# A change to a kernel

A Trainium2 kernel in raw Bass. Each change is traced through the code before it is run; then its result is given, and at the end why.

## The inputs

From the reference program:

~~~python
D_MODEL = 1024
BATCH = 1
SEQ = 256
DEPTH = 2
A_HEADS = 16
A_KV_HEADS = 4
A_HEAD_DIM = 64
A_REP = A_HEADS // A_KV_HEADS
IDX_HEADS = 8
IDX_DIM = 64
IDX_TOPK_MAX = 256
Q_BLOCK = 128
A_Q = A_HEADS * A_HEAD_DIM
A_KV = A_KV_HEADS * A_HEAD_DIM
A_IN = A_Q + 2 * A_KV + IDX_HEADS * IDX_DIM + IDX_DIM + IDX_HEADS
A_SPLITS = (A_Q, A_Q + A_KV, A_Q + 2 * A_KV, A_Q + 2 * A_KV + IDX_HEADS * IDX_DIM,
            A_Q + 2 * A_KV + IDX_HEADS * IDX_DIM + IDX_DIM)
B_HEADS = 4
B_DK = D_MODEL // 2 // B_HEADS
B_DV = D_MODEL // B_HEADS
B_GATE_RANK = 16
B_GATE_TAU = 16.0
B_CHUNK = 64
B_QK = B_HEADS * B_DK
B_V = B_HEADS * B_DV
B_IN = 2 * B_QK + 2 * B_V + B_GATE_RANK
B_SPLITS = (B_QK, 2 * B_QK, 2 * B_QK + B_V, 2 * B_QK + 2 * B_V)
D_FF = 4 * D_MODEL
ROPE_THETA = 500000.0
ROT_DIM = A_HEAD_DIM // 4
LN_EPS = 1e-5
RMS_EPS = 1e-6
DN_ALPHA = (2 * DEPTH) ** 0.25
DN_BETA = (8 * DEPTH) ** -0.25
N_A_LAYERS = (DEPTH + 1) // 2
N_B_LAYERS = DEPTH // 2
N_MIXERS = 2
def setup_inputs(seed=0):
    out = dict(first_inputs(seed))
    for name, value in second_inputs(seed + 1).items():
        if name != "x":
            out[name + "_2"] = value
    return out
def setup_inputs(seed=0):
    import zlib
    import numpy as np
    out = dict(_drawn_inputs(seed))
    spreads = {}
    factors = {'b_b_a': 7.078,
     'b_g_norm': 8.0,
     'mla_q_norm_2': 8.0,
     'mla_kv_norm_2': 8.0,
     'hgrn_lb_logits_2': 8.0,
     'hgrn_out_norm_2': 5.923}
    for name, (base, spread) in spreads.items():
        noise = np.random.default_rng([zlib.crc32(name.encode()), seed]).standard_normal(out[name].shape)
        drawn = base * np.exp(spread * noise) if base else spread * noise
        out[name] = __import__('jax').numpy.asarray(drawn.astype(out[name].dtype))
    for name, factor in factors.items():
        out[name] = (out[name] * factor).astype(out[name].dtype)
    return out
~~~

## The kernel

This version passes the check below. Parts that the changes do not touch are left out, as marked.

~~~python
from contextlib import ExitStack
import numpy as np
import concourse.bass as bass
from concourse import mybir
from concourse.alu_op_type import AluOpType as ALU
F32 = mybir.dt.float32
F32R = mybir.dt.float32r
I32 = mybir.dt.int32
ACT = mybir.ActivationFunctionType
AX_X = mybir.AxisListType.X
P = 128
SEQ = 256
TT = SEQ // P
D = 1024
KD = D // P
# ... lines 16 to 19 left out
DFF = 4 * D
# ... lines 21 to 29 left out
B_RANK = 16
# ... lines 31 to 33 left out
RING = 5
# ... lines 35 to 37 left out
FG = 256
MLP_GROUPS = DFF // FG
FFN_GROUPS = DFF2 // FG
# ... lines 41 to 56 left out
def build(nc, t, out):
    with ExitStack() as ctx:
        def sb(name, shape, dt=F32):
            return ctx.enter_context(nc.sbuf_tensor(name, shape, dt))
        class Semaphores(dict):
            def __missing__(self, name):
                self[name] = ctx.enter_context(nc.semaphore(name))
                return self[name]
        s = Semaphores()
# ... lines 66 to 73 stand in the diff
        raw = nc.alloc_sbuf_tensor_at("raw", [P, RING, CH], F32, offset=lo_home)
        lnw = sb("lnw", [P, 2, D])
        buf_home, buf = [], []
        for i in range(8):
            buf_home.append(nc.sbuf_base)
            buf.append(sb(f"buf{i}", [P, 2048]))
        hh = nc.alloc_sbuf_tensor_at("hh", [P, 4, 512], F32R, offset=buf_home[3])
        hl = nc.alloc_sbuf_tensor_at("hl", [P, 4, 512], F32R, offset=buf_home[6])
        ident = sb("ident", [P, P])
# ... lines 83 to 95 left out
        lbv = sb("lbv", [P, 5, 8])
        masks = sb("masks", [P, 8, P])
        alowT = sb("alowT", [B_RANK, SEQ])
        def bank(b, n=512):
            return ps[:, b, 0:n]
        def banks(b, n):
            return ps[:, b : b + n, :].rearrange("p b c -> p (b c)")
# ... lines 103 to 110 stand in the diff
            return w.rearrange("(k p) c -> p k c", p=P)[:, k0 : k0 + kn, c0 : c0 + cn]
        def square_chunks(name, w, c0=0):
            for q in range(4):
# ... lines 114 to 122 left out
        def mlp_chunks(layer):
            up, down = t["mlp_w_up"][layer], t["mlp_w_down"][layer]
# ... lines 125 to 170 left out
        (T_X0, T_DSA, T_X1, T_X2, T_GLA, T_X3, T_X4, T_MLA, T_X5, T_X6, T_X7, T_HGRN, T_X8, T_X9) = range(14)
# ... lines 172 to 175 left out
        def _(sp):
            for tt in range(TT):
                sp.dma_start(x[:, tt, :], t["x"][0, tt * P : (tt + 1) * P, :]).then_inc(s[f"x_landed{tt}"], 16)
            for n in range(N_CHUNKS):
                src, k, cols = source[n]
                if n >= RING:
                    sp.wait_ge(s["w_done"], n - RING + 1)
                dst = raw[:, n % RING, 0 : k * cols].rearrange("p (k c) -> p k c", k=k)
                sp.dma_start(dst, src).then_inc(s[f"raw_landed{n % RING}"], 16)
# ... lines 185 to 220 left out
        q4 = [half(0, 0).rearrange("p (h n) -> p h n", h=4), half(0, 1).rearrange("p (h n) -> p h n", h=4)]
        k4 = [half(1, 0).rearrange("p (h n) -> p h n", h=4), half(1, 1).rearrange("p (h n) -> p h n", h=4)]
        g4 = [half(2, 0).rearrange("p (h n) -> p h n", h=4), half(2, 1).rearrange("p (h n) -> p h n", h=4)]
        expo = [half(3, 0), half(3, 1)]
        decayed = [half(7, 0), half(7, 1)]
        wa2 = buf[4][0:B_RANK, 1536:2048]
# ... lines 227 to 237 left out
        staged = work
# ... lines 239 to 250 left out
        def _(pool):
# ... lines 252 to 316 left out
            for b in range(TT):
                pool.wait_ge(s["index_added"], (2, 6)[b])
                g.affine_select(out=work[:, b, 0, :], in_=score[:, b, :], compare_op=ALU.is_ge, fill=NOT_CAUSAL,
                                base=b * P, pattern=[[-1, SEQ]], channel_multiplier=1).then_inc(s["score_masked"], 1)
# ... lines 321 to 323 left out
            for b in range(TT):
                pool.wait_ge(s["chosen"], b + 1)
                g.affine_select(out=bias[:, b, :], in_=work[:, b, 1, :], compare_op=ALU.is_ge, fill=MASKED,
                                base=b * P, pattern=[[-1, SEQ]], channel_multiplier=1).then_inc(s["bias_done"], 1)
# ... lines 328 to 336 left out
            g.tensor_copy(masks[:, 7, :], ident[:, :]).then_inc(s["masks_done"], 1)
            pool.wait_ge(s["src_ready"], ready(T_DSA, 1))
            pool.dma_start(wa2, t["b_w_a2"][0]).then_inc(s["wa2_landed"], 16)
# ... lines 340 to 364 left out
            pool.wait_ge(s["src_ready"], ready(T_X7, 1))
# ... lines 366 to 372 left out
        def _(pe):
            mm = nc.tensor.matmul
            def three(o, a, b, start, stop):
                mm(o, a[0], b[0], start=start, stop=False)
                mm(o, a[1], b[0], start=False, stop=False)
                return mm(o, a[0], b[1], start=False, stop=stop)
            def weights(n, k, cols):
                slot = n % RING
                return [w[:, slot, 0 : k * cols].rearrange("p (k c) -> p k c", k=k) for w in (whi, wlo)]
            def take(n):
                pe.wait_ge(s["lo_done"], n + 1)
# ... lines 384 to 393 left out
            def operand_ready(j, tt, hf, part):
                pe.wait_ge(s["turn_lo" if part else "turn_hi"], 4 * j + 2 * tt + hf + 1)
            def by_rows(n, k, cols, k0, total_k, outs, src=(xh, xl)):
                take(n)
                rows(n, k, cols, k0, total_k, outs, src).then_inc(s["w_done"], 1)
# ... lines 399 to 412 left out
            def to_norm(j, downs, slots, ready):
                def part(q, tt, c):
# ... lines 415 to 432 left out
            def by_tile(j, src, n0, done, half, j_next, side=None):
                def part(q, c):
# ... lines 435 to 455 left out
            def rows_chunk(j, n, tt, o, at=None, within=None):
                w = weights(n, KD, FG)
                for step, (part, w_part) in enumerate(((0, 0), (0, 1), (1, 0))):
                    for kk in range(KD):
                        if step != 1 and kk % (KD // 2) == 0:
                            operand_ready(j, tt, kk // (KD // 2), part)
                        last = mm(o, (xh, xl)[part][:, kk, P * tt : P * tt + P], w[w_part][:, kk, :],
                                  start=(step == 0 and kk == 0), stop=(step == 2 and kk == KD - 1))
                    if step == at:
                        within()
                return last
            def turn_rows(b, i):
# ... lines 468 to 474 stand in the diff
                out = lambda i, tt: ps[:, i + 2 * tt, 0:256]
                take(n)
                rows_chunk(j, n, 0, out(0, 0)).then_inc(s["rows_done"], 1)
                take(n + 1)
# ... lines 479 to 502 stand in the diff
                    pe.wait_ge(s["ident_done"], 1)
                for hf in range(2):
# ... lines 505 to 510 left out
            def down(n, slot, start):
                w = weights(n, 2, D)
                for f in range(2):
                    for tt, cs, o in wide(0):
                        a = [v[:, slot, 256 * f + P * tt : 256 * f + P * tt + P] for v in (hh, hl)]
                        last = three(o, a, [v[:, f, cs] for v in w], start and f == 0, False)
                last.then_inc(s["w_done"], 1)
            def mlp(layer):
                up = lambda g: first[f"up{layer}.{g}"]
                dn = lambda g: first[f"down{layer}.{g}"]
# ... lines 521 to 528 stand in the diff
                    pe.wait_ge(s["h_lo"], hcount(layer, 0, g) + 1)
                    take(dn(g))
                    down(dn(g), g % 3, g == 0)
                for g in range(MLP_GROUPS - HOLD + 1, MLP_GROUPS):
                    hidden(g)
                held = range(MLP_GROUPS - HOLD, MLP_GROUPS)
                to_norm((T_X2, T_X4)[layer], [dn(g) for g in held], [g % 3 for g in held], [hcount(layer, 0, g) + 1 for g in held])
            def ffn(layer):
                gn_, un, dn = (lambda g, c=c: first[f"{c}{layer}.{g}"] for c in "gud")
                first_two((T_X5, T_X8)[layer], gn_(0))
                pe.wait_ge(s["p_landed"], 16 * (layer + 1))
                for tt in range(TT):
                    for q in range(2):
                        last = nc.tensor.transpose(ps[:, 0, 256 * q + P * tt : 256 * q + P * tt + P], ptok[:, tt, P * q : P * q + P], ident[:, :])
# ... lines 543 to 551 stand in the diff
                    take(dn(g))
                    if g == 0:
                        pe.wait_ge(s["p_lo"], layer + 1)
                    down(dn(g), g % 3, g == 0)
                for g in range(FFN_GROUPS - HOLD + 1, FFN_GROUPS):
                    pe.wait_ge(s["h_lo"], hcount(layer, 1, g - 2) + 1)
# ... lines 558 to 600 left out
            def decay_steps(c, steps):
                w = int(c == 2)
                F = decayed[w].rearrange("p (h n) -> p h n", h=4)
                for n_step in steps:
                    pe.wait_ge(s[f"operands{c}"], max(n_step, 1))
                    if n_step >= 2 or (n_step == 1 and c > 0):
                        pe.wait_ge(s[f"picked{c}"], max(n_step - 1, 1))
                    b0 = step_bank(c, n_step)
                    for h in range(4):
                        if n_step == 8:
                            last = mm(ps[:, b0, P * h : P * h + P], k4[w][:, h, 0:P], F[:, h, P:SEQ], start=True, stop=True)
                            continue
                        for tt in range(TT):
                            keys = k4[w][:, h, P * tt : P * tt + P]
                            if n_step == 0:
                                o = ps[:, b0 + h // 2, 256 * (h % 2) + P * tt : 256 * (h % 2) + P * tt + P]
                                last = mm(o, keys, q4[w][:, h, P * tt : P * tt + P], start=True, stop=True)
                            else:
                                m = LEVELS[8 - n_step]
                                o = ps[:, b0, 64 * (2 * h + tt) : 64 * (2 * h + tt) + 64].rearrange("p (b n) -> p b n", n=m)
                                last = mm(o, keys, F[:, h, P * tt : P * tt + P].rearrange("p (b e n) -> p b e n", e=2, n=m)[:, :, 1, :],
                                          start=True, stop=True)
                    last.then_inc(s[f"step_done{c}"], 1)
# ... lines 624 to 650 left out
            nc.tensor.transpose(ps[:, 4, 0:V_ROWS], vrow[:, :], ident[0:V_ROWS, 0:V_ROWS]).then_inc(s["vrow_turned"], 1)
# ... lines 652 to 700 left out
            take(n)
            w = weights(n, KD, B_RANK)
            for part, (w_part, x_part) in enumerate(((0, 0), (1, 0), (0, 1))):
                for kk in range(KD):
                    last = mm(ps[0:B_RANK, 0, 0:SEQ], w[w_part][:, kk, :], (xh, xl)[x_part][:, kk, :],
# ... lines 706 to 723 stand in the diff
            pe.wait_ge(s["v_out"], 4)
            for q in range(4):
                square(first["gla_r"], 0, q, q + 1)
                decay_steps(0, GLA_STEPS[q + 4])
# ... lines 728 to 797 left out
            def mla_scores(o, b, h, n):
                mm(o, qnT[:, h, b * P : b * P + P], knT[:, h, 0:n], start=True, stop=False)
                return mm(o, qrT[:, h // 2, b * P : b * P + P], krT[:, h % 2, 0:n], start=False, stop=True)
            attention(1, ATT_UNITS[1], mla_scores, lambda kt, h: vM[:, kt, P * h : P * h + P], P)
# ... lines 802 to 824 stand in the diff
                    decay_steps(c, HGRN_STEPS[q][c])
            pe.wait_ge(s["v_out"], 8)
            for q in range(4):
                square(first["hgrn_gate"], 0, q, q + 1)
                for c in (1, 2):
                    decay_steps(c, HGRN_STEPS[q + 4][c])
# ... lines 831 to 836 left out
        def _(act):
# ... lines 838 to 844 left out
            def hi_part(n):
                slot, w = n % RING, width[n]
                act.wait_ge(s[f"raw_landed{slot}"], 16 * (n // RING + 1))
                if n >= RING:
                    act.wait_ge(s["w_done"], n - RING + 1)
                a.activation(whi[:, slot, 0:w], raw[:, slot, 0:w], ACT.Copy).then_inc(s["hi_done"], 1)
            def ahead(n):
                while n_hi[0] <= min(n + LEAD, N_CHUNKS - 1):
                    hi_part(n_hi[0])
                    n_hi[0] += 1
            def turned_tile(j, tt):
                for hf in range(2):
                    u = 2 * tt + hf
                    act.wait_ge(s["turned"], 4 * j + u + 1)
                    a.activation(xh[:, 4 * hf : 4 * hf + 4, P * tt : P * tt + P],
                                 bank(4 + u).rearrange("p (k n) -> p k n", k=4), ACT.Copy).then_inc(s["turn_hi"], 1)
# ... lines 861 to 870 left out
            def rows_copy(j, n_last, i, tt):
# ... lines 872 to 875 left out
                a.activation(staged[:, i, tt, :], ps[:, i + 2 * tt, 0:256], ACT.Copy).then_inc(s["rows_out"], 1)
# ... lines 877 to 887 left out
            def mlp(layer):
                up = lambda g: first[f"up{layer}.{g}"]
                j = (T_X1, T_X3)[layer]
                for g in range(MLP_GROUPS):
                    slot = g % 3
                    r = buf[slot // 2][:, 512 * (slot % 2) : 512 * (slot % 2) + 512]
                    if g > 0:
# ... lines 895 to 905 stand in the diff
                        ahead(up(g) + 1)
                for g in range(MLP_GROUPS - HOLD, MLP_GROUPS - 1):
                    ahead(first[f"down{layer}.{g}"])
            def ffn(layer):
                gn_, un = (lambda g, c=c: first[f"{c}{layer}.{g}"] for c in "gu")
                j = (T_X5, T_X8)[layer]
                for g in range(FFN_GROUPS):
                    sl = g % 2
                    sig = buf[1][:, 512 * sl : 512 * sl + 512]
                    prod = buf[1][:, 1024 + 512 * sl : 1536 + 512 * sl]
                    if g == 0:
# ... lines 917 to 924 stand in the diff
                        act.wait_ge(s["p_turned"], layer + 1)
                        a.activation(hh[:, P_SLOT, :], bank(0), ACT.Copy).then_inc(s["p_hi"], 1)
                    ahead(un(g))
                    act.wait_ge(s["h_prod"], FFN_GROUPS * layer + g + 1)
                    a.activation(hh[:, g % 3, :], prod, ACT.Copy).then_inc(s["h_hi"], 1)
                    if 1 <= g <= FFN_GROUPS - HOLD:
# ... lines 931 to 933 left out
            def attention(kind, units):
# ... lines 935 to 944 left out
                def copies(u):
                    b, g = units[u]
                    act.wait_ge(s["probs_turned"], base + u + 1)
                    if b == 0:
                        a.activation(probT[:, u % 2, 0:256], ps[:, 4, 0:256], ACT.Copy).then_inc(s["probT_act"], 1)
                    else:
                        a.activation(probT[:, u % 2, 0:512], bank(4), ACT.Copy).then_inc(s["probT_act"], 1)
# ... lines 952 to 967 left out
            def ple(layer, j):
# ... lines 969 to 971 left out
                for u in range(4):
# ... lines 973 to 978 left out
                    a.activation(side[:, u // 2, 512 * (u % 2) : 512 * (u % 2) + 512], bank(4 + u), ACT.Copy).then_inc(s["side_out"], 1)
# ... lines 980 to 983 left out
                for u in range(4):
# ... lines 985 to 990 left out
                    a.activation(y[:, u // 2, 512 * (u % 2) : 512 * (u % 2) + 512], bank(u), ACT.Sigmoid).then_inc(s["sig_done"], 1)
            turned(T_X0)
            ahead(0)
            for w, (sn, cs) in enumerate(((sinA, cosA), (sinM, cosM))):
                act.wait_ge(s["angle_done"], w + 1)
                a.activation(sn[:, :, :], cs[:, :, :], ACT.Sin)
                a.activation(cs[:, :, :], cs[:, :, :], ACT.Sin, scale=0.5).then_inc(s["sines_done"], 1)
# ... lines 998 to 1003 left out
            for c in range(2):
                a.activation(kvi[:, 0, 512 * c : 512 * c + 512], bank(c), ACT.Copy).then_inc(s["kvi_act"], 1)
            ahead(first["dsa_small"])
            act.wait_ge(s["w_done"], first["dsa_small"] + 1)
            for tt in range(TT):
                a.activation(ikw[:, tt, :], bank(4 + tt, A_SMALL), ACT.Copy).then_inc(s["small_out"], 1)
            ahead(first["dsa_q"] + 1)
            for tt in range(TT):
                act.wait_ge(s["index_turned"], tt + 1)
                a.activation(iqT[:, :, P * tt : P * tt + P], bank(6 + tt).rearrange("p (k n) -> p k n", k=4), ACT.Copy).then_inc(s["indexT_done"], 1)
# ... lines 1014 to 1017 left out
            for u, (b, hs) in enumerate(INDEX_UNITS):
# ... lines 1019 to 1021 left out
                a.activation(relu_s[:, u % 4, :], bank(4 + u % 4), ACT.Relu, scale=float(A_HD**-0.5)).then_inc(s["index_relu"], 1)
# ... lines 1023 to 1025 left out
            for u in range(4):
                a.activation(qtok[:, u // 2, 512 * (u % 2) : 512 * (u % 2) + 512], bank(u), ACT.Copy).then_inc(s["q_out"], 1)
# ... lines 1028 to 1034 left out
            for u in range(4):
# ... lines 1036 to 1039 left out
                a.activation(qT[:, 4 * hf : 4 * hf + 4, P * tt : P * tt + P], bank((6 if tt == 0 else 4) + hf).rearrange("p (k n) -> p k n", k=4),
                             ACT.Copy).then_inc(s["qT_done"], 1)
# ... lines 1042 to 1044 left out
            turned_tile(T_DSA, 1)
            normed(0, first["dsa_o"] + 3, T_X1)
            mlp(0)
# ... lines 1048 to 1055 stand in the diff
            act.wait_ge(s["w_done"], first["gla_low"] + 1)
            a.activation(alowT[:, :], ps[0:B_RANK, 0, 0:SEQ], ACT.Copy).then_inc(s["lowT_done"], 1)
            act.wait_ge(s["rows_turned"], 2 * ROWS_AT[T_X2] + 2)
            projected(1)
            ahead(first["gla_q"] + 1)
            act.wait_ge(s["gates"], 1)
# ... lines 1062 to 1064 left out
            step(last)
            step(a.activation(expo[1], expo[0], ACT.Abs))
            step(a.activation(expo[1], expo[1], ACT.Exp, scale=-1.0))
# ... lines 1068 to 1075 stand in the diff
            a.activation(expo[0][:, 0:1008], expo[0][:, 0:1008], ACT.Exp, scale=1.0 / 16.0).then_inc(s["gate_exps"], 1)
            for q in range(4):
                ahead(first["gla_v"] + q)
            act.wait_ge(s["w_done"], first["gla_v"] + 4)
            for u in range(4):
                a.activation(vtok[:, u // 2, 512 * (u % 2) : 512 * (u % 2) + 512], bank(u), ACT.Copy).then_inc(s["v_out"], 1)
# ... lines 1082 to 1084 left out
            for u in range(4):
                a.activation(gate[:, u // 2, 512 * (u % 2) : 512 * (u % 2) + 512], bank(u), ACT.Silu).then_inc(s["r_out"], 1)
# ... lines 1087 to 1106 left out
            for tt in range(TT):
                a.activation(krtok[:, tt, :], bank(2 + tt, M_ROPE), ACT.Copy).then_inc(s["kr_out"], 1)
            for tt in range(TT):
                act.wait_ge(s["latT_full"], tt + 1)
                a.activation(xh[:, 0:4, P * tt : P * tt + P], lat[:, tt, :].rearrange("p (k n) -> p k n", k=4), ACT.Copy).then_inc(s["latT_hi"], 1)
            for c in range(2):
# ... lines 1113 to 1115 left out
                for u in range(2):
                    a.activation(qnT[:, 4 * c + 2 * u : 4 * c + 2 * u + 2, :].rearrange("p h n -> p (h n)"), bank(u), ACT.Copy).then_inc(s["qn_out"], 1)
            for c in range(2):
# ... lines 1119 to 1121 left out
                for u in range(2):
                    a.activation(knT[:, 4 * c + 2 * u : 4 * c + 2 * u + 2, :].rearrange("p h n -> p (h n)"), bank(u), ACT.Copy).then_inc(s["kn_out"], 1)
# ... lines 1124 to 1129 left out
            for tt in range(TT):
                act.wait_ge(s["qr_turned"], tt + 1)
                a.activation(qrT[:, :, P * tt : P * tt + P], bank(4 + tt).rearrange("p (k n) -> p k n", k=4), ACT.Copy).then_inc(s["qrT_done"], 1)
# ... lines 1133 to 1140 left out
            turned_tile(T_X7, 0)
            ahead(first["hgrn_f0"] - 2)
            turned_tile(T_X7, 1)
            ahead(first["hgrn_f0"] - 1)
            for w in range(2):
# ... lines 1146 to 1160 stand in the diff
            for u in range(4):
                a.activation(vtok[:, u // 2, 512 * (u % 2) : 512 * (u % 2) + 512], bank(u), ACT.Copy).then_inc(s["v_out"], 1)
            for q in range(4):
                ahead(first["hgrn_gate"] + q)
            act.wait_ge(s["w_done"], first["hgrn_gate"] + 4)
            for u in range(4):
                a.activation(gate[:, u // 2, 512 * (u % 2) : 512 * (u % 2) + 512], bank(u), ACT.Silu).then_inc(s["r_out"], 1)
# ... lines 1168 to 1176 left out
        def _(dve):
# ... lines 1178 to 1184 left out
            def lo_part(n):
                slot, w = n % RING, width[n]
                dve.wait_ge(s["hi_done"], n + 1)
                v.tensor_tensor(wlo[:, slot, 0:w], raw[:, slot, 0:w], whi[:, slot, 0:w].bitcast(F32), ALU.subtract).then_inc(s["lo_done"], 1)
            def ahead(n):
                while n_lo[0] <= min(n + LEAD, N_CHUNKS - 1):
                    lo_part(n_lo[0])
                    n_lo[0] += 1
# ... lines 1193 to 1211 left out
            def layer_norm(i, n_last, j):
# ... lines 1213 to 1218 left out
                def normal(tt):
# ... lines 1220 to 1222 left out
                    v.tensor_scalar(nm, ysum[:, tt, 0:1], ysum[:, tt, 1:2], -1.0 / D, ALU.add, ALU.mult).then_inc(s["mean_done"], 1)
                    dve.wait_ge(s["mean_done"], TT * i + tt + 1)
                    for cs in halves:
                        v.scalar_tensor_tensor(x[:, tt, cs], y[:, tt, cs], nm, lnw[:, 0, cs], ALU.add, ALU.mult).then_inc(s["gained"], 1)
# ... lines 1227 to 1236 left out
                    for c, cs in enumerate(halves):
                        dve.wait_ge(s["gained"], 4 * i + 2 * tt + c + 1)
                        v.scalar_tensor_tensor(x[:, tt, cs], x[:, tt, cs], r, lnw[:, 1, cs], ALU.mult, ALU.add).then_inc(s["src_ready"], 1)
# ... lines 1240 to 1256 left out
                        ahead(n_last + 1 + q)
                    turned(j, 1)
                    ahead(n_last + 3)
# ... lines 1260 to 1265 stand in the diff
            def mlp(layer):
                up = lambda g: first[f"up{layer}.{g}"]
                for g in range(MLP_GROUPS):
# ... lines 1269 to 1277 stand in the diff
                    if 1 <= g <= MLP_GROUPS - HOLD:
                        ahead(up(g) + 1)
                for g in range(MLP_GROUPS - HOLD, MLP_GROUPS - 1):
                    ahead(first[f"down{layer}.{g}"])
            def ffn(layer):
                gn_, un = (lambda g, c=c: first[f"{c}{layer}.{g}"] for c in "gu")
                for g in range(FFN_GROUPS):
                    sl = g % 2
# ... lines 1286 to 1301 stand in the diff
                        ahead(un(g) + 1)
                for g in range(FFN_GROUPS - HOLD, FFN_GROUPS - 1):
                    ahead(first[f"d{layer}.{g}"])
            def attention(kind, units, bias_of, scale, heads, meanwhile=None):
# ... lines 1306 to 1308 left out
                def prepare(u):
# ... lines 1310 to 1315 left out
                    dst = logit[:, u % 2, 0 : 4 * n].rearrange("p (h n) -> p h n", h=4)
                    bb = bias_of(b)[:, 0:n].unsqueeze(1).broadcast_to([P, 4, n])
                    v.scalar_tensor_tensor(dst, src, scale, bb, ALU.mult, ALU.add).then_inc(s["logit_read"], 1)
                    dve.wait_ge(s["logit_read"], base + u + 1)
                    v.tensor_reduce(negmax[:, u % 2, :], dst, AX_X, ALU.max, negate=True).then_inc(s["negmax"], 1)
# ... lines 1321 to 1344 left out
            def tree(w, op):
                for m in (2, 4, 8, 16, 32, 64):
                    pair = (expo[1] if w == 0 and m == 2 and op == ALU.add else block_decays(w, m // 2)).rearrange("p (b e) -> p b e", e=2)
# ... lines 1348 to 1351 left out
            def advance(c, n_step):
# ... lines 1353 to 1355 left out
                if m < 64:
                    nb = 512 // m
                    keys, queries = (ap.rearrange("p (b e n) -> p b e n", e=2, n=m) for ap in (K, F))
                    by = decays.rearrange("p (b e) -> p b e", e=2)
                    moved = ((keys[:, :, 0, :], by[:, :, 1:2].broadcast_to([P, nb, m])), (queries[:, :, 1, :], by[:, :, 0:1].broadcast_to([P, nb, m])))
                else:
                    keys, queries = (ap.rearrange("p (h t e n) -> p h t e n", t=TT, e=2, n=m) for ap in (K, F))
# ... lines 1363 to 1367 left out
            def pick(c, n_step):
# ... lines 1369 to 1384 left out
                queries = own.rearrange("p h t (b e n) -> p (h t) b e n", e=2, n=m)[:, :, :, 1, :]
                mk = masks[:, 7 - n_step, :].rearrange("p (b e n) -> p b e n", e=2, n=m)[:, :, 1, :].bitcast(I32)
                src = ps[:, b0, :].rearrange("p (g b n) -> p g b n", g=8, n=m)
                v.copy_predicated(queries, mk.unsqueeze(1).broadcast_to([P, 8, P // (2 * m), m]), src).then_inc(s[f"picked{c}"], 1)
            def decay_steps(c, steps):
                for n_step in steps:
                    if 1 <= n_step < 8:
                        advance(c, n_step)
                    pick(c, n_step)
# ... lines 1394 to 1500 left out
            attention(0, ATT_UNITS[0], lambda b: bias[:, b, :], float(A_HD**-0.5), A_HEADS,
                      lambda u: ahead(first["dsa_o"] + min(u - 2, 1)))
            output_operand(T_DSA)
            layer_norm(0, first["dsa_o"] + 3, T_X1)
# ... lines 1505 to 1511 stand in the diff
            v_logs = tree(0, ALU.add)
# ... lines 1513 to 1519 stand in the diff
            for q in range(4):
                ahead(first["gla_v"] + q)
                decay_steps(0, GLA_STEPS[q])
            for q in range(4):
                ahead(first["gla_r"] + q)
                decay_steps(0, GLA_STEPS[q + 4])
# ... lines 1526 to 1546 left out
            for tt in range(TT):
                dve.wait_ge(s["latT_hi"], tt + 1)
                dve.wait_ge(s["latT_full"], tt + 1)
                v.tensor_tensor(xl[:, 0:4, P * tt : P * tt + P], lat[:, tt, :].rearrange("p (k n) -> p k n", k=4),
                                xh[:, 0:4, P * tt : P * tt + P].bitcast(F32), ALU.subtract).then_inc(s["latT_lo"], 1)
# ... lines 1552 to 1573 left out
            def gates(w):
                dve.wait_ge(s["f_out"], 2 * w + 2)
                for h in range(4):
                    hc = slice(4 * w + h, 4 * w + h + 1)
                    v.tensor_scalar(k4[w][:, h, :], k4[w][:, h, :], one[:, hc], None, ALU.mult)
                    last = v.tensor_scalar(g4[w][:, h, :], g4[w][:, h, :], one[:, hc], e1[:, hc], ALU.mult, ALU.add)
# ... lines 1580 to 1602 stand in the diff
                for c in (1, 2):
                    decay_steps(c, HGRN_STEPS[q][c])
            for q in range(4):
                ahead(first["hgrn_gate"] + q)
                for c in (1, 2):
                    decay_steps(c, HGRN_STEPS[q + 4][c])
# ... lines 1609 to 1618 left out
HGRN_EARLY = [[0, 1], [2], [3]]
# ... lines 1620 to 1629 left out
def hcount(layer, kind, group):
    return (MLP_GROUPS * layer if kind == 0 else 2 * MLP_GROUPS + FFN_GROUPS * layer) + group
def ready(j, tt, hf=1):
# ... lines 1633 to 1653 left out
~~~

## The check

Each version is built for the chip and then run in the instruction-level simulator with its race detector on. The run must end, and the outputs must be finite and agree with the reference within bounds. A version can fail by a data race, a semaphore race, a deadlock, NaN or inf, wrong values, a read of memory that it has not written, or a refusal by the build. The simulator fills memory that was never written with NaN and refuses most reads of bytes that still belong to an earlier tile.

## Change 1, to the kernel above

~~~diff
--- before.py
+++ after.py
@@ -66,8 +66,8 @@
         ps = ctx.enter_context(nc.psum_tensor("ps", [P, 8, 512], F32))
         x = sb("x", [P, TT, D])
         y = sb("y", [P, TT, D])
-        xh = sb("xh", [P, KD, SEQ], F32R)
-        xl = sb("xl", [P, KD, SEQ], F32R)
+        xhl = sb("xhl", [P, KD, 2, SEQ], F32R)
+        xh, xl = xhl[:, :, 0, :], xhl[:, :, 1, :]
         whi = sb("whi", [P, RING, CH], F32R)
         lo_home = nc.sbuf_base
         wlo = sb("wlo", [P, RING, CH], F32R)
@@ -103,8 +103,12 @@
         width = []
         source = []
         first = {}
+        column_no = {}
+        BY_ROWS = {"up0.0", "up0.1", "up1.0", "up1.1", "g0.0", "u0.0", "g1.0", "u1.0", "gla_q"}
         def chunk(name, src, k, cols):
             first.setdefault(name, len(width))
+            if (k, cols) == (KD, FG) and name not in BY_ROWS:
+                column_no[len(width)] = len(column_no)
             width.append(k * cols)
             source.append((src, k, cols))
         def rows_of(w, k0, kn, c0, cn):
@@ -468,7 +472,7 @@
                 pe.wait_ge(s["rows_out"], 4 * b + 3 + i)
                 for f in range(2):
                     for tt in range(TT):
-                        last = nc.tensor.transpose(ps[:, 4 + i, 256 * f + P * tt : 256 * f + P * tt + P], staged[:, i, tt, P * f : P * f + P], ident[:, :])
+                        last = nc.tensor.transpose(ps[:, 6 + i, 256 * f + P * tt : 256 * f + P * tt + P], staged[:, i, tt, P * f : P * f + P], ident[:, :])
                 last.then_inc(s["rows_turned"], 1)
             def first_two(j, n):
                 b = ROWS_AT[j]
@@ -479,24 +483,24 @@
                 rows_chunk(j, n + 1, 0, out(1, 0), 1, lambda: turn_tile(j, x, 1)).then_inc(s["rows_done"], 1)
                 rows_chunk(j, n, 1, out(0, 1)).then_inc(s["w_done"], 1)
                 rows_chunk(j, n + 1, 1, out(1, 1), 0, lambda: turn_rows(b, 0)).then_inc(s["w_done"], 1)
-            def columns(w, o, f0=0, f1=2):
-                for f in range(f0, f1):
+            def columns(n, b, within=None):
+                k = column_no[n]
+                if k >= 2:
+                    pe.wait_ge(s["summed"], k - 1)
+                take(n)
+                w = weights(n, KD, FG)
+                for f in range(2):
+                    if f == 1 and within:
+                        within()
                     for kk in range(KD):
-                        last = three(o[:, 256 * f : 256 * f + 256], [v[:, kk, P * f : P * f + P] for v in w],
-                                     [v[:, kk, :] for v in (xh, xl)], kk == 0, kk == KD - 1)
-                return last
-            def turn_to_columns(j, n, o):
+                        mm(bank(b + f), w[0][:, kk, P * f : P * f + P], xhl[:, kk, :, :].rearrange("p a n -> p (a n)"), start=(kk == 0), stop=False)
+                        last = mm(bank(b + f, 256), w[1][:, kk, P * f : P * f + P], xh[:, kk, :], start=False, stop=(kk == KD - 1))
+                last.then_inc(s["w_done"], 1)
+            def turn_to_columns(j, n, b):
                 for tt in range(TT):
                     turn_tile(j, x, tt)
-                take(n)
-                w = weights(n, KD, FG)
-                for step, (w_part, part) in enumerate(((0, 0), (1, 0), (0, 1))):
-                    for kk in range(KD):
-                        if step != 1 and kk % (KD // 2) == 0:
-                            operand_ready(j, 1, kk // (KD // 2), part)
-                        mm(o[:, 0:256], w[w_part][:, kk, 0:P], (xh, xl)[part][:, kk, :], start=(step == 0 and kk == 0),
-                           stop=(step == 2 and kk == KD - 1))
-                columns(w, o, 1).then_inc(s["w_done"], 1)
+                operand_ready(j, 1, 1, 1)
+                columns(n, b)
             def turn_tile(j, src, tt):
                 if j == 0:
                     pe.wait_ge(s[f"x_landed{tt}"], 16)
@@ -521,8 +525,7 @@
                 first_two((T_X1, T_X3)[layer], up(0))
                 turn_rows(ROWS_AT[(T_X1, T_X3)[layer]], 1)
                 def hidden(g):
-                    take(up(g))
-                    columns(weights(up(g), KD, FG), bank(4 + g % 3)).then_inc(s["w_done"], 1)
+                    columns(up(g), 4 + 2 * (g % 2))
                 for g in range(MLP_GROUPS - HOLD):
                     if g > 0:
                         hidden(g + 1)
@@ -543,9 +546,10 @@
                 last.then_inc(s["p_turned"], 1)
                 turn_rows(ROWS_AT[(T_X5, T_X8)[layer]], 1)
                 def hidden(g):
-                    for w, n in enumerate((gn_(g), un(g))):
-                        take(n)
-                        columns(weights(n, KD, FG), bank(4 + 2 * (g % 2) + w)).then_inc(s["w_done"], 1)
+                    columns(gn_(g), 4)
+                    if g == 1:
+                        pe.wait_ge(s["h_prod"], FFN_GROUPS * layer + 1)
+                    columns(un(g), 6)
                 for g in range(FFN_GROUPS - HOLD):
                     hidden(g + 1)
                     pe.wait_ge(s["h_lo"], hcount(layer, 1, g) + 1)
@@ -706,18 +710,16 @@
                               start=(part == 0 and kk == 0), stop=(part == 2 and kk == KD - 1))
             last.then_inc(s["w_done"], 1)
             turn_rows(ROWS_AT[T_X2], 1)
-            n = first["gla_k"]
-            take(n)
-            columns(weights(n, KD, FG), bank(2), 0, 1)
-            pe.wait_ge(s["lowT_done"], 1)
-            pe.wait_ge(s["wa2_landed"], 16)
-            for h in range(4):
-                last = mm(ps[:, 6 + h // 2, 256 * (h % 2) : 256 * (h % 2) + 256], wa2[:, P * h : P * h + P], alowT[:, :], start=True, stop=True)
-            last.then_inc(s["gates"], 1)
-            columns(weights(n, KD, FG), bank(2), 1, 2).then_inc(s["w_done"], 1)
-            take(n + 1)
-            columns(weights(n + 1, KD, FG), bank(3)).then_inc(s["w_done"], 1)
-            pe.wait_ge(s["qk_out"], 4)
+            def gate_logits():
+                pe.wait_ge(s["lowT_done"], 1)
+                pe.wait_ge(s["wa2_landed"], 16)
+                pe.wait_ge(s["qk_out"], 2)
+                for h in range(4):
+                    last = mm(ps[:, 6 + h // 2, 256 * (h % 2) : 256 * (h % 2) + 256], wa2[:, P * h : P * h + P], alowT[:, :], start=True, stop=True)
+                last.then_inc(s["gates"], 1)
+            columns(first["gla_k"], 2, gate_logits)
+            columns(first["gla_k"] + 1, 0)
+            pe.wait_ge(s["summed"], column_no[first["gla_k"] + 1] + 1)
             for q in range(4):
                 square(first["gla_v"], 0, q, q + 1)
                 decay_steps(0, GLA_STEPS[q])
@@ -802,23 +804,17 @@
             by_tile(T_MLA, y, first["mla_o"], "acc_done", "half_done", T_X5)
             ffn(0)
             ple(0, T_X6)
-            turn_to_columns(T_X7, first["hgrn_f0"], bank(0))
-            def half_columns(name, b, q):
-                n = first[name] + q
-                take(n)
-                columns(weights(n, KD, FG), bank(b + q)).then_inc(s["w_done"], 1)
-            half_columns("hgrn_f0", 0, 1)
+            turn_to_columns(T_X7, first["hgrn_f0"], 0)
+            columns(first["hgrn_f0"] + 1, 2)
             for q in range(2):
-                half_columns("hgrn_q0", 4, q)
+                columns(first["hgrn_q0"] + q, 2 * q)
             for q in range(2):
-                half_columns("hgrn_f1", 2, q)
+                columns(first["hgrn_f1"] + q, 2 * q)
             decay_steps(1, HGRN_EARLY[0])
-            pe.wait_ge(s["f_out"], 2)
             for q in range(2):
-                half_columns("hgrn_q1", 0, q)
+                columns(first["hgrn_q1"] + q, 2 * q)
                 decay_steps(1, HGRN_EARLY[1 + q])
-            pe.wait_ge(s["f_out"], 4)
-            pe.wait_ge(s["qk_out"], 8)
+            pe.wait_ge(s["summed"], column_no[first["hgrn_q1"] + 1] + 1)
             for q in range(4):
                 square(first["hgrn_v"], 0, q, q + 1)
                 for c in (1, 2):
@@ -895,11 +891,9 @@
                         ahead(up(g))
                     if g < 2:
                         act.wait_ge(s["rows_turned"], 2 * ROWS_AT[j] + g + 1)
-                    else:
-                        act.wait_ge(s["w_done"], up(g) + 1)
-                    a.activation(r, bank(4 + g % 3), ACT.Relu).then_inc(s["h_act"], 1)
-                    act.wait_ge(s["h_act"], hcount(layer, 0, g) + 1)
-                    a.activation(hh[:, slot, :], r, ACT.Square).then_inc(s["h_hi"], 1)
+                        a.activation(r, bank(6 + g), ACT.Relu).then_inc(s["h_act"], 1)
+                    act.wait_ge(s["h_full"], MLP_GROUPS * layer + g + 1)
+                    a.activation(hh[:, slot, :], buf[2][:, 512 * slot : 512 * slot + 512], ACT.Copy).then_inc(s["h_hi"], 1)
                     if g == 0:
                         rows_copy(j, up(0) - 1, 1, 1)
                     if 1 <= g <= MLP_GROUPS - HOLD:
@@ -917,8 +911,8 @@
                         act.wait_ge(s["rows_turned"], 2 * ROWS_AT[j] + 1)
                     else:
                         ahead(gn_(g))
-                        act.wait_ge(s["w_done"], gn_(g) + 1)
-                    a.activation(sig, bank(4 + 2 * sl), ACT.Silu).then_inc(s["h_act"], 1)
+                        act.wait_ge(s["summed"], column_no[gn_(g)] + 1)
+                    a.activation(sig, bank(6) if g == 0 else sig, ACT.Silu).then_inc(s["h_act"], 1)
                     if g == 0:
                         rows_copy(j, gn_(0) - 1, 1, 1)
                         ahead(gn_(0))
@@ -1048,8 +1042,7 @@
             normed(1, first["gla_q"] - 1, T_X2)
             ahead(first["gla_q"] - 1)
             def projected(q):
-                dst = (q4[0] if q < 2 else k4[0])[:, 2 * (q % 2) : 2 * (q % 2) + 2, :].rearrange("p h n -> p (h n)")
-                a.activation(dst, bank((4, 5, 2, 3)[q]), ACT.Copy, scale=float(P**-0.5) if q < 2 else 1.0).then_inc(s["qk_out"], 1)
+                a.activation(q4[0][:, 2 * q : 2 * q + 2, :].rearrange("p h n -> p (h n)"), bank(6 + q), ACT.Copy, scale=float(P**-0.5)).then_inc(s["qk_out"], 1)
             act.wait_ge(s["rows_turned"], 2 * ROWS_AT[T_X2] + 1)
             projected(0)
             rows_copy(T_X2, first["gla_q"] - 1, 1, 1)
@@ -1068,8 +1061,6 @@
             a.activation(expo[1], expo[1], ACT.Ln, bias=1.0).then_inc(s["tail_done"], 1)
             for q in range(2):
                 ahead(first["gla_k"] + q)
-                act.wait_ge(s["w_done"], first["gla_k"] + q + 1)
-                projected(2 + q)
             act.wait_ge(s["gate_logs"], 1)
             a.activation(block_decays(0, 1), expo[1], ACT.Exp, scale=1.0 / 16.0).then_inc(s["gate_exps"], 1)
             act.wait_ge(s["gate_logs"], 2)
@@ -1146,15 +1137,17 @@
                 for q in range(2):
                     n = first[f"hgrn_f{w}"] + q
                     ahead(n)
-                    act.wait_ge(s["w_done"], n + 1)
+                    act.wait_ge(s["summed"], column_no[n] + 1)
                     pair = lambda ap: ap[:, 2 * q : 2 * q + 2, :].rearrange("p h n -> p (h n)")
-                    a.activation(pair(k4[w]), bank(2 * w + q), ACT.Sigmoid, scale=-1.0)
-                    a.activation(pair(g4[w]), bank(2 * w + q), ACT.Sigmoid).then_inc(s["f_out"], 1)
+                    a.activation(pair(k4[w]), pair(g4[w]), ACT.Sigmoid, scale=-1.0).then_inc(s["k_sig"], 1)
+                    act.wait_ge(s["k_sig"], 2 * w + q + 1)
+                    a.activation(pair(g4[w]), pair(g4[w]), ACT.Sigmoid).then_inc(s["f_out"], 1)
                 for q in range(2):
                     ahead(first[f"hgrn_q{w}"] + q)
-                act.wait_ge(s["w_done"], first[f"hgrn_q{w}"] + 2)
                 for q in range(2):
-                    a.activation(q4[w][:, 2 * q : 2 * q + 2, :].rearrange("p h n -> p (h n)"), bank((4, 0)[w] + q), ACT.Silu).then_inc(s["qk_out"], 1)
+                    act.wait_ge(s["summed"], column_no[first[f"hgrn_q{w}"] + q] + 1)
+                    queries = q4[w][:, 2 * q : 2 * q + 2, :]
+                    a.activation(queries, queries, ACT.Silu).then_inc(s["qk_out"], 1)
             for q in range(4):
                 ahead(first["hgrn_v"] + q)
             act.wait_ge(s["w_done"], first["hgrn_v"] + 4)
@@ -1260,6 +1253,11 @@
                 else:
                     turned(j, 1)
                     ahead(n_last)
+            def sum_parts(n, b, dst):
+                dve.wait_ge(s["w_done"], n + 1)
+                v.tensor_reduce(dst, ps[:, b : b + 2, :].rearrange("p f (a n) -> p f n a", a=2), AX_X, ALU.add).then_inc(s["summed"], 1)
+            def two(ap):
+                return ap.rearrange("p (f n) -> p f n", f=2)
             def output_operand(j):
                 for tt in range(TT):
                     turned(j, tt)
@@ -1269,9 +1267,14 @@
                     slot = g % 3
                     r = buf[slot // 2][:, 512 * (slot % 2) : 512 * (slot % 2) + 512]
                     full = buf[2][:, 512 * slot : 512 * slot + 512]
-                    ahead(up(g))
-                    dve.wait_ge(s["h_act"], hcount(layer, 0, g) + 1)
-                    v.tensor_tensor(full, r, r, ALU.mult).then_inc(s["h_full"], 1)
+                    if g > 0:
+                        ahead(up(g))
+                    if g < 2:
+                        dve.wait_ge(s["h_act"], 2 * layer + g + 1)
+                    else:
+                        sum_parts(up(g), 4 + 2 * (g % 2), two(r))
+                        dve.wait_ge(s["summed"], column_no[up(g)] + 1)
+                    v.scalar_tensor_tensor(full, r, 0.0, r, ALU.max, ALU.mult).then_inc(s["h_full"], 1)
                     dve.wait_ge(s["h_hi"], hcount(layer, 0, g) + 1)
                     dve.wait_ge(s["h_full"], MLP_GROUPS * layer + g + 1)
                     v.tensor_tensor(hl[:, slot, :], full, hh[:, slot, :].bitcast(F32), ALU.subtract).then_inc(s["h_lo"], 1)
@@ -1286,16 +1289,21 @@
                     sig = buf[1][:, 512 * sl : 512 * sl + 512]
                     prod = buf[1][:, 1024 + 512 * sl : 1536 + 512 * sl]
                     ahead(gn_(g))
+                    if g > 0:
+                        sum_parts(gn_(g), 4, two(sig))
                     ahead(un(g))
                     if g == 0:
                         dve.wait_ge(s["p_hi"], layer + 1)
                         v.tensor_tensor(hl[:, P_SLOT, :], bank(0), hh[:, P_SLOT, :].bitcast(F32), ALU.subtract).then_inc(s["p_lo"], 1)
-                    dve.wait_ge(s["h_act"], hcount(layer, 1, g) + 1)
                     if g == 0:
                         dve.wait_ge(s["rows_turned"], 2 * ROWS_AT[(T_X5, T_X8)[layer]] + 2)
+                        source_u = bank(7)
                     else:
-                        dve.wait_ge(s["w_done"], un(g) + 1)
-                    v.tensor_tensor(prod, sig, bank(5 + 2 * sl), ALU.mult).then_inc(s["h_prod"], 1)
+                        sum_parts(un(g), 6, two(prod))
+                        dve.wait_ge(s["summed"], column_no[un(g)] + 1)
+                        source_u = prod
+                    dve.wait_ge(s["h_act"], 4 + FFN_GROUPS * layer + g + 1)
+                    v.tensor_tensor(prod, sig, source_u, ALU.mult).then_inc(s["h_prod"], 1)
                     dve.wait_ge(s["h_hi"], hcount(layer, 1, g) + 1)
                     v.tensor_tensor(hl[:, g % 3, :], prod, hh[:, g % 3, :].bitcast(F32), ALU.subtract).then_inc(s["h_lo"], 1)
                     if 1 <= g <= FFN_GROUPS - HOLD:
@@ -1505,7 +1513,9 @@
             mlp(0)
             layer_norm(1, first["gla_q"] - 1, T_X2)
             ahead(first["gla_low"])
-            ahead(first["gla_k"] + 1)
+            for q in range(2):
+                ahead(first["gla_k"] + q)
+                sum_parts(first["gla_k"] + q, 2 - 2 * q, k4[0][:, 2 * q : 2 * q + 2, :])
             dve.wait_ge(s["tail_done"], 1)
             v.scalar_tensor_tensor(expo[1], expo[0], 0.0, expo[1], ALU.min, ALU.subtract).then_inc(s["gate_logs"], 1)
             dve.wait_ge(s["gate_logs"], 1)
@@ -1513,7 +1523,7 @@
             v_logs.then_inc(s["gate_logs"], 1)
             dve.wait_ge(s["masks_done"], 1)
             dve.wait_ge(s["att_zeroed"], 1)
-            dve.wait_ge(s["qk_out"], 4)
+            dve.wait_ge(s["qk_out"], 2)
             dve.wait_ge(s["gate_exps"], 1)
             v.tensor_tensor(decayed[0], q4[0].rearrange("p h n -> p (h n)"), block_decays(0, 1), ALU.mult).then_inc(s["operands0"], 1)
             dve.wait_ge(s["gate_exps"], 2)
@@ -1580,23 +1590,29 @@
                 step(last)
                 step(tree(w, ALU.mult))
             def decayed_queries(w):
-                dve.wait_ge(s["qk_out"], 6 + 2 * w)
+                dve.wait_ge(s["qk_out"], 4 + 2 * w)
                 v.tensor_tensor(decayed[w], q4[w].rearrange("p h n -> p (h n)"), block_decays(w, 1), ALU.mult).then_inc(s[f"operands{w + 1}"], 1)
+            def summed_half(name, q, dst):
+                n = first[name] + q
+                ahead(n)
+                sum_parts(n, 2 * q, dst[:, 2 * q : 2 * q + 2, :])
             for q in range(2):
-                ahead(first["hgrn_f0"] + q)
+                summed_half("hgrn_f0", q, g4[0])
+            ahead(first["hgrn_q0"])
             gates(0)
             for q in range(2):
-                ahead(first["hgrn_q0"] + q)
+                summed_half("hgrn_q0", q, q4[0])
+            ahead(first["hgrn_f1"])
             dve.wait_ge(s["att_zeroed"], 2)
             decayed_queries(0)
             for q in range(2):
-                ahead(first["hgrn_f1"] + q)
+                summed_half("hgrn_f1", q, g4[1])
             decay_steps(1, HGRN_EARLY[0])
+            ahead(first["hgrn_q1"])
             gates(1)
-            ahead(first["hgrn_q1"])
-            decay_steps(1, HGRN_EARLY[1])
-            ahead(first["hgrn_q1"] + 1)
-            decay_steps(1, HGRN_EARLY[2])
+            for q in range(2):
+                summed_half("hgrn_q1", q, q4[1])
+                decay_steps(1, HGRN_EARLY[1 + q])
             decayed_queries(1)
             for q in range(4):
                 ahead(first["hgrn_v"] + q)
~~~

### Trace

1. The diff, hunk by hunk.
 - `xh` and `xl` become strided views of one `xhl [P, KD, 2, SEQ]`, with the same bytes in total.
 - `column_no` numbers the (KD, FG) chunks outside `BY_ROWS`.
 - `turn_rows` writes banks 6+i instead of 4+i.
 - `columns` fills banks b and b+1, 512 columns each, after a wait on the new `summed`.
 - `turn_to_columns` waits once for the operand, then calls `columns`.
 - PE MLP uses banks 4/5 and 6/7 by g%2. PE FFN uses 4/5 for gate and 6/7 for up, with an `h_prod` wait at g=1.
 - PE GLA uses banks 2/3 then 0/1, with `gate_logits` in the middle. PE HGRN alternates 0/1 and 2/3.
 - ACT reads summed SBUF values; `k_sig` is new; `h_act` and `qk_out` counts shrink.
 - DVE gains `sum_parts` (a `tensor_reduce` from two banks) and new waits.

2. Arithmetic and operands. Each kk issues `mm(bank(b + f), w[0].., xhl[:, kk, :, :]...)`: left half whi·xh, right half whi·xl. The second matmul adds wlo·xh to the left half. Does `start` harm the halves? At kk=0 the first matmul clears and writes all 512 columns; later ones have start False and add. The Trainium skill's PSUM page says a start clears the whole bank, and each f has its own bank, so neither clears the other. The right half never gets a stop=True of its own; the same page says that flag has no observable effect on hardware. N=512 fp32 is one bank.

3. `sum_parts` reads `"p f (a n) -> p f n a"`, shape [P,2,256,2], and reduces a into [P,2,256]. `two(r)` and `k4[0][:, 2q:2q+2, :]` have that shape, in F32. One PSUM input on VectorE is legal. Three of four products were kept before, and the same three are kept now.

4. Numbering. Chunk k waits `summed >= k - 1`, so chunks 0..k-2 are summed. Printed column users are up g≥2, `gla_k` (2), g/u g≥1 and the eight HGRN chunks; DVE sums each once, in that order. Layer 0 gives up0.2 k=0 through up0.15 k=13, then gla_k 14 and 15. Could another (8, 256) chunk, taken by rows, receive a number and stall the count? The `chunk` calls are left out, so this is not decidable; no printed line shows one.

5. `turn_rows` into bank 6. Turned tile tt=1 occupies banks 6 and 7 (`bank(4 + u)`). The transpose runs inside `rows_chunk(j, n + 1, 1, ..., 0, ...)`. Is the low-part read of bank 6 finished? The preceding `rows_chunk(j, n, 1, ...)` ends with step 2, calling `operand_ready(j, 1, hf, 1)` for both halves, so `turn_lo` has reached 4j+4. Closed for both banks.

6. MLP. g=0: ACT Relu of bank 6, DVE waits `h_act` 2·layer+1, forms `full`, ACT copies it to `hh` after `h_full`. g=1 uses bank 7. PE at loop g=1 runs hidden(2) into 4/5; loop g=2 runs hidden(3) into 6/7 after `h_lo >= 2`, so both Relu reads are over. hidden(4), k=2, waits `summed >= 1`, the sum of up0.2. At g=15, k=13 waits 12, the sum of up0.13.

7. The removed ACT `w_done` wait protected `hh[slot]` against PE's down(g-3). ACT now waits `h_full` g+1; DVE raised that after `sum_parts` waited `w_done` for up(g), and PE issued down(g-3) before up(g). For `full`, DVE waited `h_hi` at g-3. `r` is read by DVE only, from g=2 on after `summed`.

8. DVE drops `ahead(up(0))`. Who makes the low parts of up0 and up1? `layer_norm` calls `ahead(n_last + 3)` in its q-loop branch and `ahead(n_last)` in its else branch; for the norm before an MLP n_last+1 = up0 and n_last+2 = up1. The branch condition and the value of `LEAD` are left out, so the printed lines do not decide which call makes them.

9. FFN. `h_act` totals 4 from the two MLPs, then 4+FFN_GROUPS·layer+g+1: consistent. hidden(1) writes 4/5, free since `turn_lo`. Before 6/7 PE waits `h_prod` for g=0, whose multiply follows ACT's Silu of bank 6 and itself reads bank 7. Does that wait close a cycle? DVE g=0 needs `p_hi` and `rows_turned`, both from PE work queued earlier. At g=2, gate waits for k-2, gate g=1. `sig` and `prod` slots are reused at g+2, after `h_hi`. ACT's in-place Silu waits `summed`; DVE's product waits both `summed` and `h_act`.

10. GLA. Banks 2/3: `turn_rows(..., 1)` waited rows_out 4b+4, so all four row outputs are copied out. Inside `columns(first["gla_k"], 2, gate_logits)` the accumulation of f=0 is already complete. The logits overwrite 6/7 after `qk_out >= 2`, both projected reads. Banks 0/1 come next; bank 0 held the low-rank output, whose copy raised `lowT_done`, awaited in `gate_logits`. ACT reaches `projected(1)` before waiting `gates`, so there is no cycle.

11. `k4[0]` is now written by DVE. PE's wait `summed >= column_no[gla_k+1] + 1` precedes decay step 0. DVE's `advance` changes the keys later; its own wait lines are left out, but PE reads the same keys in step 0 and the passing code had to order that read. `q4` is covered by `qk_out >= 2`.

12. HGRN. `operand_ready(j, 1, 1, 1)` is 4j+4, all low parts, each made from its high part. Chunks alternate 0,2,0,2,..., each waiting for the sum two back. DVE writes raw f into g4; ACT writes k4 from it, waits `k_sig` 2w+q+1, then overwrites g4; gates wait `f_out` 2w+2. `qk_out` becomes 2+2=4 for w=0 and 6 for w=1, matching `4 + 2 * w`.

13. Order against deadlock. PE: f0, f0+1, q0, q0+1, f1, f1+1, early [0,1], q1, early [2], q1+1, early [3]. DVE sums and steps follow the same sequence, with `ahead(first["hgrn_q1"])` and gates(1) between. gates(1) waits on ACT, which needs only the f1 sums. PE's q1 waits for the sum of f1. No cycle appears. `step_bank` is left out; formerly q1 and f1 held banks 0 to 3 around those steps, and the new live banks are those same four.

14. Removed PE waits `f_out` 2 and 4 and `qk_out` 8 guarded PSUM reuse; the final `summed` wait before `hgrn_v` replaces them. Operand reads of q4/k4 still go through `operands1` and `operands2`.

15. Weighing: no fault follows from the printed lines. The riskiest new access is PE's overwrite of banks 6/7 in FFN hidden(1), closed by `pe.wait_ge(s["h_prod"], FFN_GROUPS * layer + 1)`. The remaining doubt is the unseen chunk list behind `column_no`. The forecast is a pass.

Verdict before the run: it passes the check (chance of passing: 74 in 100).

### Result

The version deadlocked.

~~~text
DeadlockException: Deadlock detected!
simulate(): machine quiescent with 17 timeline(s) still parked — deadlock:
  Core 0: ACT waits for DVE, DVE waits for ACT.
  Core 0: ACT is stuck at I-8327 (Activation, kernel.py:896): h_full (Sem209) is 0 and must be >= 1. DVE I-9744 (TensorScalarPtr, kernel.py:1277) would add 1, but comes 1 instruction after I-9742, where DVE is stuck; 31 more instructions would add to it.
  Core 0: DVE is stuck at I-9742 (TensorTensor, kernel.py:1181): hi_done (Sem200) is 15 and must be >= 16. ACT I-8332 (Activation, kernel.py:846) would add 1, but co
~~~

## Trying a fix

ACT is stuck at line 896, the copy into `hh` for g=0 of `mlp(0)`, where `h_full` is 0 and needs 1. DVE is stuck in `lo_part(15)`: `hi_done` is 15 and needs 16. DVE's `full`, I-9744, comes just behind that. The next `hi_part` is ACT's I-8332, behind the stuck copy; the message is cut there. DVE's `lo_part(15)` likely belongs to `layer_norm`'s last `ahead`. The old `Square` needed nothing from DVE, so ACT went on to `rows_copy` and `hi_part`; the added `h_full` wait closed the cycle. A repair must let ACT make DVE's pending high parts before that wait. `rows_copy` goes first. FFN's ACT already calls `ahead(un(g))` before `h_prod`.

~~~diff
--- before.py
+++ after.py
@@ -893,8 +893,9 @@
                         act.wait_ge(s["rows_turned"], 2 * ROWS_AT[j] + g + 1)
                         a.activation(r, bank(6 + g), ACT.Relu).then_inc(s["h_act"], 1)
+                    if g == 0:
+                        rows_copy(j, up(0) - 1, 1, 1)
+                        ahead(up(1) + 1)
                     act.wait_ge(s["h_full"], MLP_GROUPS * layer + g + 1)
                     a.activation(hh[:, slot, :], buf[2][:, 512 * slot : 512 * slot + 512], ACT.Copy).then_inc(s["h_hi"], 1)
-                    if g == 0:
-                        rows_copy(j, up(0) - 1, 1, 1)
                     if 1 <= g <= MLP_GROUPS - HOLD:
                         ahead(up(g) + 1)
~~~

`ahead(up(1) + 1)` reaches the furthest chunk named in `layer_norm`, `n_last + 3`, so `lo_part(15)` can run and `full` follows. `rows_copy` likely waits for up(1)'s `w_done`, by which the ring slots the early high parts need are free; PE gets there without `h_full`. From g=1 on, both engines call `ahead(up(g))` before the wait. The remaining risk is a second fault that the deadlock hid, in the FFN, GLA or HGRN part. A pass is more likely than not. Chance of passing: 72 in 100.

The patched version passed the check.

The run confirms that the deadlock is gone and that no second fault fails the check; the patched version was not run on a chip. The patch cures the fault: ACT's work now precedes its wait, and the change stays whole. It gives up making the first `hh` copy before `rows_copy` and the early high parts. Neither the moved `rows_copy` nor the added `ahead` was tested alone. The "must" above is too strong: ACT's old `Square` for the first group, which does not wait for DVE, would also open this cycle, but would take back part of the change. That `rows_copy` waits for up(1)'s `w_done`, and which `ahead` holds `lo_part(15)`, are guesses at left-out lines.

## Why change 1 failed

The deciding rule is that an engine must issue, before a wait, everything that the signalling engine first needs from it, directly or through another engine. It follows from queue order: the Trainium skill's PSUM page calls the ScalarE and VectorE queues strict FIFO. Before the change ACT squared `r` itself, and between its `Relu` and its `Square` it waited only for its own `h_act`.

A chip would hang too (not run): the code's waits form the cycle, and the skill's page on hangs lists unsatisfiable waits as a cause.

The trace in hindsight. Step 6 went wrong. It noted "ACT copies it to `hh` after `h_full`" and followed banks and PE counts, but never asked what DVE must finish before raising `h_full`, or where ACT produces that. Step 7 then treated the new wait only as a replacement for `w_done`.

Step 8 came close: it asked who makes the low parts of up0 and up1, but not who makes the high parts that `lo_part` needs.

The printed code held the warning. Before GLA, ACT follows `normed(1, first["gla_q"] - 1, T_X2)` with `ahead(first["gla_q"] - 1)`. Before `mlp(0)` no such call follows `normed`; ACT's next printed `ahead` in the loop is at g=1, behind the new wait. The body of `normed` and the value of `LEAD` are left out, so these lines warn but do not decide. Steps 9, 10 and 13 looked for cycles in the FFN, GLA and HGRN; no step looked for one in the MLP.

Step 9 misattributed a signal: `p_hi` is raised by ACT's copy into `hh[:, P_SLOT, :]`, not by PE, which raises the `p_turned` that ACT waits for. Step 14 credited the final `summed` wait with too much: the bank reuse by `hgrn_q1`, which `f_out` 2 guarded, is now guarded by the `summed` wait inside `columns`. Step 15 then placed the remaining doubt in the chunk list rather than in the new `h_full` wait.

To carry over. When a change makes an engine wait for another that it formerly ran ahead of, list what the other engine's queue needs before it signals, and check that whatever of it comes from the first engine, directly or through a third, is issued before the new wait, the first trip included.
